# A change to a kernel

A Trainium2 kernel in Tile. Each change is traced through the code before it is run; then its result is given, and at the end why.

## The inputs

From the reference program:

~~~python
D_MODEL = 1024
BATCH = 1
SEQ = 256
DEPTH = 4
N_MIXERS = 3
D_FF = 2816
EPS = 1e-6
D_RNN = D_MODEL
RG_BLOCK = 128
RG_NBLOCKS = D_RNN // RG_BLOCK
RG_CONV = 4
RG_C = 8.0
FOX_HEADS = 16
FOX_HEAD_DIM = D_MODEL // FOX_HEADS
Q_BLOCK = 128
CV_KERNEL = 31
kernel_name = 'hybrid_rglru_fox_conformer_macaron'
~~~

The reference program's inputs, by name, type and shape:

~~~text
x: float32 [1, 256, 1024]
ffn_norm: float32 [4, 2, 1024]
ffn_w_in: float32 [4, 2, 1024, 5632]
ffn_w_out: float32 [4, 2, 2816, 1024]
mix_norm: float32 [4, 1024]
rg_w_in: float32 [2, 1024, 2048]
rg_conv_w: float32 [2, 4, 1024]
rg_conv_b: float32 [2, 1024]
rg_w_a: float32 [2, 8, 128, 128]
rg_b_a: float32 [2, 1024]
rg_w_x: float32 [2, 8, 128, 128]
rg_b_x: float32 [2, 1024]
rg_lambda: float32 [2, 1024]
rg_w_out: float32 [2, 1024, 1024]
fox_w_in: float32 [1, 1024, 3088]
fox_b_f: float32 [1, 16]
fox_q_norm: float32 [1, 64]
fox_k_norm: float32 [1, 64]
fox_w_out: float32 [1, 1024, 1024]
cv_w_in: float32 [1, 1024, 2048]
cv_b_in: float32 [1, 2048]
cv_dw_w: float32 [1, 31, 1024]
cv_dw_b: float32 [1, 1024]
cv_ln_g: float32 [1, 1024]
cv_ln_b: float32 [1, 1024]
cv_w_out: float32 [1, 1024, 1024]
cv_b_out: float32 [1, 1024]
~~~

## The kernel

This version passes the check below. Parts that the changes do not touch are left out, as marked.

~~~python
import numpy as np
import concourse.bass as bass
import concourse.tile as tile
from concourse import bacc as _bacc
from concourse import mybir
from concourse.bass_utils import run_bass_kernel_spmd as _run
from concourse.masks import make_identity
F32 = mybir.dt.float32
F32R = mybir.dt.float32r
I32 = mybir.dt.int32
AF = mybir.ActivationFunctionType
ALU = mybir.AluOpType
AX = mybir.AxisListType.X
PSUM = bass.MemoryType.PSUM
P = 128
D = 1024
KD = D // P
T = 256
TT = T // P
DEPTH = 4
FF = 2816
NF = FF // P
EPS = 1e-6
HEADS = 16
HD = 64
FPAD = 32
CK = 31
RK = 4
PADC = T + CK - 1
PADR = T + RK - 1
NEG = -1.0e30
SHARED = 3
CV_IN = (6, 7)
DVE_TAPS = [(0, 0, CK), (2, 0, CK), (5, 0, CK), (3, 15, 25)]
POOL_TAPS = [(1, 0, CK), (3, 0, 15), (4, 0, CK)]
PE_TAPS = [(3, 25, CK), (6, 0, CK), (7, 0, CK)]
MIXERS = [(i % 3, i // 3) for i in range(DEPTH)]
VEC = {}
# ... lines 39 to 50 left out
NVEC = _off
N_IN = DEPTH * 2 * NF + 2 * 8 + 12 + 8
N_OUT = DEPTH * 2 * NF + DEPTH * KD
class Feed:
    def __init__(self, nc, src, n, width, pool, raw_bufs, part_bufs, tag):
        self.nc, self.src, self.n, self.width = nc, src, n, width
        self.pool, self.raw_bufs, self.part_bufs, self.tag = pool, raw_bufs, part_bufs, tag
        self.raw, self.parts, self.plan, self.pieces = {}, {}, {}, {}
        self.nd = self.ns = self.nu = 0
    def load(self, upto):
        while self.nd < min(upto, self.n):
            t = self.pool.tile([P, self.width], F32, tag=self.tag + "r", bufs=self.raw_bufs,
                               name=f"{self.tag}r{self.nd}")
            for c in self.cuts(self.nd):
                self.nc.sync.dma_start(t[:, c], self.src[self.nd][:, c])
            self.raw[self.nd] = t
            self.nd += 1
    def cuts(self, i):
        n = self.pieces.get(i, 1)
        w = self.width // n
        return [slice(j * w, (j + 1) * w) for j in range(n)]
    def split_steps(self):
# ... lines 73 to 75 left out
        hi, lo = (self.pool.tile([P, self.width], F32R, tag=self.tag + x, bufs=self.part_bufs,
# ... lines 77 to 81 left out
        for c in self.cuts(i):
            if cast == "act":
                nc.scalar.activation(hi[:, c], raw[:, c], AF.Copy)
            else:
                nc.vector.tensor_copy(hi[:, c], raw[:, c])
            rest.tensor_tensor(lo[:, c], raw[:, c], hi[:, c].bitcast(F32), op=ALU.subtract)
            yield
    def split(self, upto):
        while self.ns < min(upto, self.n):
            for _ in self.split_steps():
                pass
    def take(self):
        self.split(self.nu + 1)
        r = self.parts.pop(self.nu)
        self.nu += 1
        return r
    def ahead(self, depth):
        self.split(self.nu + depth)
        self.load(self.ns + self.raw_bufs)
class Trunk:
    def __init__(self, nc, tc, ap, nsub):
        self.nc, self.tc, self.ap, self.nsub = nc, tc, ap, nsub
    def build(self, pools):
        nc = self.nc
        self.const, self.wpool, self.work, self.slab, self.psum = pools
        c = self.const
        self.fin = Feed(nc, self.ap["win"], N_IN, 2 * D, self.wpool, 2, 3, "wi")
        self.fout = Feed(nc, self.ap["wout"], N_OUT, D, self.wpool, 3, 3, "wo")
        self.x = [c.tile([P, 2, T], F32, name=f"x{b}") for b in range(4)]
        self.vec = c.tile([P, NVEC], F32, name="vec")
        nc.sync.dma_start(self.x[0], self.ap["xT"][:, 0:2, :])
        nc.sync.dma_start(self.vec, self.ap["vec"])
        self.fin.pieces[0] = 4
        self.fin.load(1)
        for b in range(1, 4):
            nc.sync.dma_start(self.x[b], self.ap["xT"][:, 2 * b:2 * b + 2, :])
        self.fin.load(2)
        self.fout.load(2)
        self.ident = c.tile([P, P], F32, name="ident")
        make_identity(nc, self.ident)
        self.ones = c.tile([P, P], F32, name="ones")
        nc.gpsimd.memset(self.ones, 1.0)
        self.seq = 0
        self.fin.plan[0] = ("dve", "dve")
        self.fin.pieces[1] = 2
        first = self.fin.split_steps()
        for b in range(4):
            self.prep_hi(b, 0, False)
            next(first)
            self.prep_lo(b, 0)
        for _ in first:
            pass
        self.fin.split(2)
        for b in range(4):
            self.prep_sq(b, 0)
        for s in range(self.nsub):
            l, part = divmod(s, 3)
            last = s == self.nsub - 1
            if part != 1:
                hook = None
                if s == 0:
                    hook = self.setup_lambda()
                elif s + 1 < self.nsub and part == 0 and MIXERS[l][0] == 2:
                    hook = self.conv_setup()
                self.ffn(s, last, hook, 1 if s == 0 else 6)
            else:
                kind, slot = MIXERS[l]
                for i in (2, 3):
                    self.fin.plan[self.fin.nu + i] = ("act", "pool")
                (self.rg, self.fox, self.conv)[kind](s, slot, last)
    def v(self, name, i=None):
        o, n = VEC[name]
        if i is None:
            return self.vec[:, o:o + n]
        return self.vec[:, o + i:o + i + 1]
    def prep_hi(self, b, s, sq=True):
        nc = self.nc
        if b == 0:
            self.xh, self.xl = ([self.work.tile([P, 2, T], F32R, tag=f"x{p}{i}", bufs=1,
                                                name=f"x{p}{s}_{i}") for i in range(4)]
                                for p in "hl")
            self.acc = self.work.tile([P, 2, T], F32, tag="acc", bufs=1, name=f"acc{s}")
        for j in range(2):
            nc.scalar.activation(self.xh[b][:, j], self.x[b][:, j], AF.Copy,
                                 scale=self.v(f"norm{s}", 2 * b + j))
        if sq:
            self.prep_sq(b, s)
    def prep_sq(self, b, s):
        nc = self.nc
        if b == 0:
            nc.scalar.activation(self.acc, self.x[b], AF.Square)
        else:
            sq = self.work.tile([P, 2, T], F32, tag="sq", bufs=2, name=f"sq{s}_{b}")
            nc.scalar.activation(sq, self.x[b], AF.Square)
            nc.gpsimd.tensor_tensor(self.acc, self.acc, sq, op=ALU.add)
    def prep_lo(self, b, s):
        for j in range(2):
            self.nc.vector.scalar_tensor_tensor(self.xl[b][:, j], self.x[b][:, j],
                                                self.v(f"norm{s}", 2 * b + j),
                                                self.xh[b][:, j].bitcast(F32),
                                                op0=ALU.mult, op1=ALU.subtract)
    def pr(self, shape=None):
        self.seq += 1
        return self.psum.tile(shape or [P, 2, T], F32, tag="pr", bufs=3, name=f"pr{self.seq}")
    def st(self, shape):
        self.seq += 1
        return self.psum.tile(shape, F32, tag="st", bufs=1, name=f"st{self.seq}")
    def tmp(self, shape, tag, bufs=1, dt=F32):
        self.seq += 1
        return self.work.tile(shape, dt, tag=tag, bufs=bufs, name=f"{tag}_{self.seq}")
    def rsqrt(self, z, shape, tag, iters=3):
        nc = self.nc
        y = self.tmp(shape, tag + "y")
        t = self.tmp([P, T], "sg", 2)[:, :shape[1]]
        nc.vector.tensor_scalar(y.bitcast(I32), z.bitcast(I32), -0.5, 1597463007.0,
                                op0=ALU.mult, op1=ALU.add)
        for _ in range(iters):
            nc.vector.tensor_tensor(t, z, y, op=ALU.mult)
            nc.vector.scalar_tensor_tensor(t, t, -0.5, y, op0=ALU.mult, op1=ALU.mult)
            nc.vector.scalar_tensor_tensor(y, t, 1.5, y, op0=ALU.add, op1=ALU.mult)
        return y
    def norm_stat(self):
        nc = self.nc
        ps = self.st([P, T])
        for j in range(2):
            nc.tensor.matmul(ps, self.ones, self.acc[:, j], start=(j == 0), stop=(j == 1))
        z = self.tmp([P, T], "h", 2)
        nc.vector.tensor_scalar(z, ps, 1.0 / D, EPS, op0=ALU.mult, op1=ALU.add)
        self.r_b = self.rsqrt(z, [P, T], "r")
    def bcast_cols(self, ps, cols):
        for i, col in enumerate(cols):
            self.nc.tensor.transpose(ps[:, i * P:(i + 1) * P], col.to_broadcast([P, P]), self.ident)
    def rb(self, n):
        return self.r_b[:, None, :].to_broadcast([P, n, T])
    def xk(self, k):
        return self.xh[k // 2][:, k % 2], self.xl[k // 2][:, k % 2]
    def in_steps(self, ps, ahead=2):
        nc = self.nc
        hi, lo = self.fin.take()
        hi = hi.rearrange("p (k j c) -> p k j c", k=KD, j=2)
        lo = lo.rearrange("p (k j c) -> p k j c", k=KD, j=2)
        for k in range(KD):
            xh, xl = self.xk(k)
            for j in range(2):
                for i, (w, m) in enumerate(((hi, xh), (hi, xl), (lo, xh))):
                    nc.tensor.matmul(ps[:, j], w[:, k, j], m,
                                     start=(k == 0 and j == 0 and i == 0),
                                     stop=(k == KD - 1 and i == 2), skip_group_check=True)
            yield
        self.fin.ahead(ahead)
    def in_unit(self, hook=None, at=2, ahead=2):
        ps = self.pr()
        for k, _ in enumerate(self.in_steps(ps, ahead)):
            if hook and k + 1 == at:
                hook()
        return ps
    def bank(self, b):
        self.seq += 1
        return self.psum.tile([P, 2, T], F32, tag=f"o{b}", bufs=1, name=f"o{b}_{self.seq}")
    def open_out(self):
        self.o = [self.bank(b) for b in range(4)]
    def out_mm(self, m, w, y, first, last):
        hi, lo = w
        yh, yl = y
        for i, (wt, mv) in enumerate(((hi, yh), (hi, yl), (lo, yh))):
            self.nc.tensor.matmul(self.o[m // 2][:, m % 2], wt[:, m * P:(m + 1) * P], mv,
                                  start=(first and m % 2 == 0 and i == 0), stop=(last and i == 2),
                                  skip_group_check=True)
    def out_steps(self, y, first, ahead=True):
        w = self.fout.take()
        for m in range(KD):
            self.out_mm(m, w, y, first, False)
            yield
        if ahead:
            self.fout.ahead(2)
    def out_unit(self, y, first, ahead=True):
        for _ in self.out_steps(y, first, ahead):
            pass
    def out_tail(self, ys, s, last, coef, bias=None):
        nc = self.nc
        ws = [self.fout.take() for _ in ys]
        for b in range(4):
            for i, y in enumerate(ys):
                for j in range(2):
                    self.out_mm(2 * b + j, ws[i], y, False, i == len(ys) - 1)
            if bias is None:
                nc.vector.scalar_tensor_tensor(self.x[b], self.o[b], coef, self.x[b],
                                               op0=ALU.mult, op1=ALU.add)
            else:
                for j in range(2):
                    nc.vector.scalar_tensor_tensor(self.x[b][:, j], self.o[b][:, j],
                                                   self.v(bias, 2 * b + j), self.x[b][:, j],
                                                   op0=ALU.add, op1=ALU.add)
            if last:
                nc.sync.dma_start(self.ap["out"][:, 2 * b:2 * b + 2, :], self.x[b])
            else:
                self.prep_hi(b, s + 1)
                if b:
# ... lines 280 to 282 left out
    def y_pair(self):
        self.seq += 1
        return (self.work.tile([P, T], F32R, tag="yh", bufs=4, name=f"yh{self.seq}"),
                self.work.tile([P, T], F32R, tag="yl", bufs=4, name=f"yl{self.seq}"))
    def ffn(self, s, last, hook=None, pace=0):
        nc = self.nc
        ps, ys = {}, {}
        def evac(p):
            gu = self.tmp([P, 2, T], "gu", 2)
            nc.vector.tensor_tensor(gu, ps.pop(p), self.rb(2), op=ALU.mult)
            sg = self.tmp([P, T], "sg", 2)
            nc.scalar.activation(sg, gu[:, 0], AF.Silu)
            h = self.tmp([P, T], "h", 2)
            nc.vector.tensor_tensor(h, sg, gu[:, 1], op=ALU.mult)
            yh, yl = ys[p] = self.y_pair()
            nc.scalar.activation(yh, h, AF.Copy)
            nc.vector.tensor_tensor(yl, h, yh.bitcast(F32), op=ALU.subtract)
        lag = 3
        for p in range(NF):
            ps[p] = self.in_unit(self.norm_stat if p == 1 else None, 1, 0 if p == 1 else 2)
            if p == 1:
                evac(0)
                self.fin.ahead(2)
                evac(1)
                self.fout.ahead(2)
            elif p > 1:
                if p == lag:
                    self.open_out()
                if p >= lag:
                    self.out_unit(ys.pop(p - lag), p == lag)
                evac(p)
            if p > 3 and hook:
                for _ in range(pace):
                    next(hook, None)
        for k in range(NF - lag, NF - 2):
            self.out_unit(ys.pop(k), False)
        self.out_tail([ys.pop(NF - 2), ys.pop(NF - 1)], s, last, 0.5)
    def log_sigmoid(self, z, n):
        nc = self.nc
        a, k, f, e, q, w = (self.tmp([P, TT * HEADS], "ls" + i)[:, :n] for i in "akfeqw")
        ki = self.tmp([P, TT * HEADS], "lsi", dt=I32)[:, :n]
        nc.vector.scalar_tensor_tensor(a, z, -1.0, z, op0=ALU.mult, op1=ALU.max)
        nc.vector.tensor_scalar(a, a, 86.0, None, op0=ALU.min)
# ... lines 326 to 329 left out
        nc.vector.tensor_scalar(ki, k, -8388608.0, 1065353216.0, op0=ALU.mult, op1=ALU.add)
        yield
        nc.scalar.activation(f, f, AF.Tanh, scale=0.5)
        yield
        nc.vector.tensor_scalar(e, f, 1.0, None, op0=ALU.add)
        nc.vector.reciprocal(e, e)
        nc.vector.tensor_scalar(f, f, -1.0, 1.0, op0=ALU.mult, op1=ALU.add)
        nc.vector.tensor_tensor(e, e, f, op=ALU.mult)
        nc.vector.tensor_tensor(e, e, ki.bitcast(F32), op=ALU.mult)
        yield
        nc.vector.tensor_scalar(w, e, 2.0, None, op0=ALU.add)
        nc.vector.reciprocal(w, w)
        nc.vector.tensor_tensor(w, e, w, op=ALU.mult)
        nc.vector.tensor_tensor(q, w, w, op=ALU.mult)
        nc.vector.tensor_scalar(f, q, 1.0 / 17.0, 1.0 / 15.0, op0=ALU.mult, op1=ALU.add)
        yield
        for d in (13.0, 11.0, 9.0, 7.0, 5.0, 3.0, 1.0):
            nc.vector.tensor_tensor(f, f, q, op=ALU.mult)
            nc.vector.tensor_scalar(f, f, 1.0 / d, None, op0=ALU.add)
            yield
        nc.vector.tensor_tensor(f, f, w, op=ALU.mult)
        nc.vector.tensor_scalar(z, z, 0.0, None, op0=ALU.min)
        nc.vector.scalar_tensor_tensor(z, f, -2.0, z, op0=ALU.mult, op1=ALU.add)
    def setup_lambda(self):
        nc = self.nc
        z = self.const.tile([P, 2 * KD], F32, name="lsl")
        nc.vector.tensor_copy(z, self.v("lam"))
        yield from self.log_sigmoid(z, 2 * KD)
        self.c2 = self.const.tile([P, 2 * KD], F32, name="c2")
        self.c4 = self.const.tile([P, 2 * KD], F32, name="c4")
# ... lines 360 to 362 left out
        for s in range(2):
            for nm, lst in (("rba", self.hba), ("rbx", self.hbx)):
                t = self.const.tile([P, KD], F32, name=f"h{nm}{s}")
                nc.vector.tensor_scalar(t, self.v(f"{nm}{s}"), 0.5, None, op0=ALU.mult)
                lst.append(t)
    def slabs(self, n):
        self.seq += 1
        return [self.slab.tile([P, KD * PADC], F32, tag=f"s{i}", bufs=1, name=f"s{i}_{self.seq}")
                for i in range(n)]
    def rg(self, s, slot, last):
        nc = self.nc
        S = self.slabs(6)
# ... lines 375 to 380 left out
        ps = {}
        def lift(j):
            nc.vector.tensor_tensor(up[:, 2 * j:2 * j + 2, RK - 1:], ps.pop(j), self.rb(2),
                                    op=ALU.mult)
        def taps(j):
            for k in range(RK):
                for n in (2 * j, 2 * j + 1):
                    wk = self.v(f"rcw{slot}", k * KD + n)
                    if k == 0:
                        nc.vector.tensor_scalar(uc[:, n], up[:, n, 0:T], wk,
                                                self.v(f"rcb{slot}", n),
                                                op0=ALU.mult, op1=ALU.add)
                    else:
                        nc.vector.scalar_tensor_tensor(uc[:, n], up[:, n, k:k + T], wk, uc[:, n],
                                                       op0=ALU.mult, op1=ALU.add)
        def gates(n):
            pg = self.bank(n % 4)
            for g in range(2):
                nc.tensor.matmul(pg[:, g], wg[:, g, n], uc[:, n], start=True, stop=True)
            nc.scalar.activation(tr[:, n], pg[:, 0], AF.Tanh, scale=0.5,
                                 bias=self.hba[slot][:, n:n + 1])
            nc.scalar.activation(ti[:, n], pg[:, 1], AF.Tanh, scale=0.5,
                                 bias=self.hbx[slot][:, n:n + 1])
        def decay(n):
            i = slot * KD + n
            c2, c4 = self.c2[:, i:i + 1], self.c4[:, i:i + 1]
            nc.scalar.activation(ee[:, n], tr[:, n], AF.Exp, scale=c2, bias=c2)
            nc.scalar.activation(tr[:, n], tr[:, n], AF.Tanh, scale=c4, bias=c4)
        def recip(g):
            n = slice(4 * g, 4 * g + 4)
            nc.vector.tensor_scalar(ee[:, n], ee[:, n], 0.5, 0.5, op0=ALU.mult, op1=ALU.add)
            m = b[:, n]
            nc.vector.scalar_tensor_tensor(m, tr[:, n], 1.0, ee[:, n],
                                           op0=ALU.subtract, op1=ALU.mult)
            nc.vector.scalar_tensor_tensor(ee[:, n], m, 2.0, ee[:, n], op0=ALU.add, op1=ALU.mult)
            nc.vector.scalar_tensor_tensor(uc[:, n], ti[:, n], 1.0, uc[:, n],
                                           op0=ALU.add, op1=ALU.mult)
            nc.gpsimd.tensor_tensor(uc[:, n], uc[:, n], ee[:, n], op=ALU.mult)
            nc.vector.tensor_scalar(ee[:, n], ee[:, n], 2.0, -1.0, op0=ALU.mult, op1=ALU.add)
        gt = v8(S[3])
        def evac_g(j):
            n = slice(2 * j, 2 * j + 2)
            nc.vector.tensor_tensor(gt[:, n], ps.pop(4 + j), self.rb(2), op=ALU.mult)
        def drive(n):
            nc.vector.tensor_tensor(b[:, n], tr[:, n], uc[:, n], op=ALU.mult)
            for i in range(n.start, n.stop):
                nc.vector.tensor_tensor_scan(ti[:, i], ee[:, i], b[:, i], 0.0,
                                             op0=ALU.mult, op1=ALU.add)
        lo4, hi4 = slice(0, 4), slice(4, 8)
        base = self.fin.nu
        for i in (4, 5, 7, 8, 9):
            self.fin.plan[base + i] = ("act", "pool")
        self.fin.plan[base + 6] = ("dve", "pool")
        for i in range(2):
            self.fout.plan[self.fout.nu + i] = ("act", "pool")
        ps[0] = self.in_unit()
        ps[1] = self.in_unit(self.norm_stat)
        lift(0)
        lift(1)
        taps(0)
        ps[2] = self.in_unit()
        taps(1)
        lift(2)
        taps(2)
        ps[3] = self.in_unit()
        lift(3)
        taps(3)
        for n in range(4):
            gates(n)
        for n in range(4):
            decay(n)
        ps[4] = self.in_unit()
        recip(0)
        for n in range(4, 8):
            gates(n)
        for n in range(4, 8):
            decay(n)
        ps[5] = self.in_unit()
        evac_g(0)
        recip(1)
        for n in (lo4, hi4):
            nc.scalar.activation(tr[:, n], tr[:, n], AF.Sqrt, scale=-1.0)
        self.fout.ahead(2)
        ps[6] = self.in_unit()
        evac_g(1)
        drive(lo4)
        nc.scalar.activation(gt[:, lo4], gt[:, lo4], AF.Gelu_apprx_tanh)
        ps[7] = self.in_unit()
        evac_g(2)
        ys = {}
# ... lines 471 to 475 left out
        def rest():
            drive(hi4)
            evac_g(3)
            nc.scalar.activation(gt[:, hi4], gt[:, hi4], AF.Gelu_apprx_tanh)
# ... lines 480 to 483 left out
        def a(n):
            if n < KD:
                first(n)
        def b(n):
            if n < KD:
                yh, _ = ys[n] = self.y_pair()
                cast(n, yh)
        def c(n):
            if n < KD:
                yh, yl = ys[n]
                src = rest(n)
                nc.vector.tensor_tensor(yl, src, yh.bitcast(F32), op=ALU.subtract)
# ... lines 496 to 514 left out
    def fox(self, s, slot, last):
        nc = self.nc
        S = self.slabs(6)
# ... lines 518 to 521 left out
        nbv = lambda h: nbt[(h % 8) // 4][:, (h % 4) * 3 * P:(h % 4 + 1) * 3 * P]
# ... lines 523 to 530 left out
        mask, tri = carve(12, 3 * P), carve(15, P)
# ... lines 532 to 543 left out
        rows = self.tmp([P, 2, T], "sq", 2)
# ... lines 545 to 550 left out
        def v_unit(c, hook=None):
# ... lines 552 to 554 left out
            for i in range(2):
                k = 2 * c + i
                xh, xl = self.xk(k)
                for tt in range(TT):
                    for hf in range(2):
                        dst = ob[2 * tt + hf].rearrange("p a b -> p (a b)")
                        for n, (a, w) in enumerate(((xh, hi), (xl, hi), (xh, lo))):
                            nc.tensor.matmul(dst, a[:, tt * P:(tt + 1) * P],
                                             w[:, i, hf * 512:(hf + 1) * 512],
                                             start=(k == 0 and n == 0),
                                             stop=(k == KD - 1 and n == 2))
                    if hook and i == 0 and tt == 0:
                        hook()
            self.fin.ahead(2)
        r_tok = self.tmp([P, TT], "rtok")
        r2 = self.tmp([P, TT], "r2")
        def token_rsqrt():
            ps = self.pr()
            for tt in range(TT):
                nc.tensor.transpose(ps[:, 0, tt * P:(tt + 1) * P], self.r_b[:, tt * P:(tt + 1) * P],
                                    self.ident)
            nc.vector.tensor_copy(r_tok, ps[:, 0, ::P])
            nc.vector.tensor_tensor(r2, r_tok, r_tok, op=ALU.mult)
        def forget_mm():
            ps = fps[0] = self.st([P, T])
            for k in range(KD):
                xh, xl = self.xk(k)
                for i, (w, m) in enumerate(((wfh, xh), (wfh, xl), (wfl, xh))):
                    nc.tensor.matmul(ps[:FPAD], w[:, k], m, start=(k == 0 and i == 0),
                                     stop=(k == KD - 1 and i == 2))
        def forget_turn():
            nc.vector.tensor_tensor(rows[:FPAD, 0], fps[0][:FPAD], self.r_b[:FPAD], op=ALU.mult)
            ps = self.st([P, TT, P])
            for tt in range(TT):
                nc.tensor.transpose(ps[:, tt], rows[:, 0, tt * P:(tt + 1) * P], self.ident)
            nc.vector.tensor_tensor(lg, ps[:, :, :HEADS],
                                    self.v("bf")[:, None, :].to_broadcast([P, TT, HEADS]),
                                    op=ALU.add)
            for _ in self.log_sigmoid(lg.rearrange("p a b -> p (a b)"), TT * HEADS):
                pass
        fps = {}
        cum = self.tmp([P, TT, HEADS], "cum")
        ncum = self.tmp([P, TT, HEADS], "ncum")
        def cumsum():
            ps = self.st([P, TT, HEADS])
            nc.tensor.matmul(ps[:, 0], tri, lg[:, 0], start=True, stop=True)
            nc.tensor.matmul(ps[:, 1], tri, lg[:, 1], start=True, stop=False)
            nc.tensor.matmul(ps[:, 1], self.ones, lg[:, 0], start=False, stop=True)
            nc.vector.tensor_copy(cum, ps)
            nc.vector.tensor_scalar(ncum, ps, -1.0, None, op0=ALU.mult)
        def bias_head(h, ps):
            self.bcast_cols(ps, [ncum[:, t, h:h + 1] for t in range(TT)])
            dst = nbv(h)
            nc.vector.scalar_tensor_tensor(dst[:, :P], ps[:, :P], cum[:, 0, h:h + 1], mask[:, :P],
                                           op0=ALU.add, op1=ALU.add)
            nc.vector.scalar_tensor_tensor(dst[:, P:], ps[:, :T], cum[:, 1, h:h + 1], mask[:, P:],
                                           op0=ALU.add, op1=ALU.add)
        sqs, stp, rqk = {}, {}, {}
        def qk_evac(b, ps):
            sq = sqs[b] = self.tmp([P, 2, T], "gu", 2)
            nc.scalar.activation(sq, ps, AF.Square)
            nc.scalar.activation(q[:, b], ps[:, 0], AF.Copy, scale=q8)
            nc.scalar.activation(kk[:, b], ps[:, 1], AF.Copy, scale=self.v("kg", 0))
        def qk_stat(b):
            if b % 4 == 0:
                stp[b // 4] = self.st([P, 2, T])
            nc.tensor.matmul(stp[b // 4][:FPAD], hsel[:, b % 4], sqs.pop(b),
                             start=(b % 4 == 0), stop=(b % 4 == 3))
        def qk_turn(g):
            nc.scalar.copy(rows[:FPAD], stp.pop(g)[:FPAD])
            ps = self.st([P, 2 * TT, P])
            for i in range(2 * TT):
                nc.tensor.transpose(ps[:, i], rows[:, i // TT, (i % TT) * P:(i % TT + 1) * P],
                                    self.ident)
            z = self.tmp([P, 2, TT, 8], "qz")
            nc.vector.tensor_tensor(z, ps[:, :, :8].rearrange("p (j t) h -> p j t h", j=2),
                                    r2[:, None, :, None].to_broadcast([P, 2, TT, 8]), op=ALU.mult)
            nc.vector.tensor_scalar(z, z, 1.0 / HD, EPS, op0=ALU.mult, op1=ALU.add)
            y = self.rsqrt(z.rearrange("p j t h -> p (j t h)"), [P, 32], "qk")
            r = rqk[g] = self.tmp([P, 2, TT, 8], "rqk", 2)
            nc.vector.tensor_tensor(r, y.rearrange("p (j t h) -> p j t h", j=2, t=TT),
                                    r_tok[:, None, :, None].to_broadcast([P, 2, TT, 8]),
                                    op=ALU.mult)
        def k_norm(g, banks):
            wides = []
            for i in range(4):
                wide = nbt[i % 2][:, 12 * P:14 * P] if i < 2 else sqw[i - 2]
                nc.vector.tensor_copy(
                    wide.rearrange("p (t h d) -> p t h d", t=TT, h=2),
                    rqk[g][:, 1, :, 2 * i:2 * i + 2, None].to_broadcast([P, TT, 2, HD]))
                wides.append(wide)
            for i in range(4):
                for tt in range(TT):
                    nc.tensor.transpose(banks[i][:, tt * P:(tt + 1) * P],
                                        wides[i][:, tt * P:(tt + 1) * P], self.ident)
                nc.vector.tensor_tensor(kk[:, 4 * g + i], kk[:, 4 * g + i], banks[i], op=ALU.mult)
        sqw = [nbt[i][:, 14 * P:16 * P] for i in range(2)]
        pb, pts, ops_, ys = {}, {}, {}, {}
        def flat(tag, w):
            if tag == "pr":
                return self.pr([P, w])
            self.seq += 1
            return self.psum.tile([P, w], F32, tag=tag, bufs=1, name=f"{tag}_{self.seq}")
        def scores(h, tag):
            b, hh = divmod(h, 2)
            rows = slice(hh * HD, (hh + 1) * HD)
            ps = flat(tag, 3 * P)
            nc.tensor.matmul(ps[:, :P], q[rows, b, :P], kk[rows, b, :P], start=True, stop=True)
            nc.tensor.matmul(ps[:, P:], q[rows, b, P:], kk[rows, b, :], start=True, stop=True)
            sc = scb[h % 2]
            nm, den, inv = (self.tmp([P, TT], t, 2) for t in ("nm", "den", "inv"))
            for tt, sl in ((0, slice(0, P)), (1, slice(P, 3 * P))):
                nc.vector.scalar_tensor_tensor(sc[:, sl], ps[:, sl],
                                               rqk[b // 4][:, 0, tt, h % 8:h % 8 + 1],
                                               nbv(h)[:, sl], op0=ALU.mult, op1=ALU.add)
                nc.vector.tensor_reduce(nm[:, tt:tt + 1], sc[:, sl], axis=AX, op=ALU.max,
                                        negate=True)
                nc.scalar.activation(sc[:, sl], sc[:, sl], AF.Exp, bias=nm[:, tt:tt + 1],
                                     accum_out=den[:, tt:tt + 1])
# ... lines 674 to 678 left out
        def turn(h, tag):
            ps = flat(tag, 3 * P)
            sc = pb.pop(h)
            for i in range(3):
                nc.tensor.transpose(ps[:, i * P:(i + 1) * P], sc[:, i * P:(i + 1) * P], self.ident)
            t = pts[h] = ptb[h % 2]
            nc.scalar.copy(t, ps)
        def pv(h, tag):
            b, hh = divmod(h, 2)
            rows = slice(hh * HD, (hh + 1) * HD)
            if hh == 0:
                ops_[b] = flat(tag, T)
            ps = ops_[b]
            t = pts.pop(h)
            nc.tensor.matmul(ps[rows, :], v_sb[:, 0, h * HD:(h + 1) * HD], t[:, :T],
                             start=True, stop=False, skip_group_check=True)
            nc.tensor.matmul(ps[rows, P:], v_sb[:, 1, h * HD:(h + 1) * HD], t[:, T:],
                             start=False, stop=True, skip_group_check=True)
            if hh == 1:
                ops_.pop(b)
                yh, yl = ys[b] = self.y_pair()
                nc.scalar.activation(yh, ps, AF.Copy)
                nc.vector.tensor_tensor(yl, ps, yh.bitcast(F32), op=ALU.subtract)
        base = self.fin.nu
        for i in (10, 11, 12, 13):
            self.fin.plan[base + i] = ("act", "pool")
        for i in range(KD):
            self.fout.plan[self.fout.nu + i] = ("act", "pool")
        v_unit(0)
        v_unit(1, self.norm_stat)
        forget_mm()
        v_unit(2)
        token_rsqrt()
        forget_turn()
        v_unit(3)
        for tt in range(TT):
            for hf in range(2):
                nc.scalar.activation(v_sb[:, tt, hf * 512:(hf + 1) * 512],
                                     ob[2 * tt + hf].rearrange("p a b -> p (a b)"), AF.Copy,
                                     scale=r_tok[:, tt:tt + 1])
        for b in range(6):
            ps = self.in_unit()
            qk_evac(b, ps)
            if b == 0:
                cumsum()
            else:
                qk_stat(b - 1)
            if 1 <= b <= 4:
                for h in (2 * b - 2, 2 * b - 1):
                    bias_head(h, flat(f"o{h % 2}", T))
            if b == 3:
                self.fout.ahead(2)
            if b == 4:
                qk_turn(0)
            if b == 5:
                k_norm(0, [flat(f"o{i}", T) for i in range(4)])
        def pump(gen, n):
            for _ in range(n):
                if next(gen, gen) is gen:
                    return
        def heads(h0, tags, gen, n, ahead):
            for i in range(10):
                if i < 8:
                    scores(h0 + i, tags[i % 2])
                pump(gen, n)
                if 1 <= i < 9:
                    turn(h0 + i - 1, tags[2])
                if ahead and i % 2 and i > 1:
                    two = self.pr()
                    for j in range(2):
                        bias_head(h0 + 8 + i - 3 + j, two[:, j])
                if i >= 2:
                    pv(h0 + i - 2, tags[3])
            for _ in gen:
                pass
        def late_qk():
            for b in (6, 7):
                ps = self.pr()
                yield from self.in_steps(ps)
                qk_evac(b, ps)
                qk_stat(b - 1)
            yield
            qk_stat(7)
            yield
            qk_turn(1)
        heads(0, ("o0", "o1", "o2", "o3"), late_qk(), 2, True)
        self.open_out()
        self.out_unit(ys.pop(0), True)
        k_norm(1, [self.pr([P, T]) for _ in range(2)] * 2)
        def early_out():
            for k in (1, 2, 3):
                yield from self.out_steps(ys.pop(k), False)
        heads(8, ("pr", "pr", "pr", "pr"), early_out(), 2, False)
        for k in range(4, 6):
            self.out_unit(ys.pop(k), False)
        self.out_tail([ys.pop(6), ys.pop(7)], s, last, 1.0)
    def conv_setup(self):
        self.cs = self.slabs(6)
        per = KD * PADC // P
        self.dg = {}
        for n, k0, k1 in PE_TAPS:
            for k in range(k0, k1):
                i, j = divmod(len(self.dg), per)
                t = self.dg[n, k] = self.cs[2 + i][:, j * P:(j + 1) * P]
                self.nc.gpsimd.tensor_tensor(t, self.ident,
                                             self.v("cdw", k * KD + n).to_broadcast([P, P]),
                                             op=ALU.mult)
                yield
        self.hp = self.cs[0].rearrange("p (n t) -> p n t", n=KD)
        self.nc.gpsimd.memset(self.hp[:, :, 0:CK - 1], 0.0)
    def conv(self, s, slot, last):
        nc = self.nc
        hp = self.hp
        cv = self.cs[1][:, :KD * T].rearrange("p (n t) -> p n t", n=KD)
        ps = {}
        def evac(n):
            t = self.tmp([P, 2, T], "gu", 2)
            nc.vector.tensor_tensor(t, ps.pop(n), self.rb(2), op=ALU.mult)
            sg = self.tmp([P, T], "sg", 2)
            nc.scalar.activation(sg, t[:, 1], AF.Sigmoid, bias=self.v("cbin", KD + n))
            nc.vector.scalar_tensor_tensor(hp[:, n, CK - 1:], t[:, 0], self.v("cbin", n), sg,
                                           op0=ALU.add, op1=ALU.mult)
        w = lambda n, k: self.v("cdw", k * KD + n)
        done, pend, pcs = {}, [], {}
        def dve_taps():
            left = [[n, k0, list(range(k0, k1))] for n, k0, k1 in DVE_TAPS]
            turn = 0
            while left:
                turn = 1 - turn if len(left) > 1 else 0
                n, k0, ks = left[turn]
                k = ks.pop(0)
# ... lines 810 to 815 left out
                if not ks:
                    left.pop(turn)
                yield n, not ks
        def pool_taps():
            for n, k0, k1 in POOL_TAPS:
                for k in range(k0, k1):
                    dst = cv[:, n] if k == k0 else self.tmp([P, T], "h", 2)
                    nc.scalar.activation(dst, hp[:, n, k:k + T], AF.Copy, scale=w(n, k))
                    if k > k0:
                        nc.gpsimd.tensor_tensor(cv[:, n], cv[:, n], dst, op=ALU.add)
                    yield n, k == k1 - 1
        def pe_taps():
            for n, k0, k1 in PE_TAPS:
                pc = pcs[n] = self.pr([P, T])
                for k in range(k0, k1):
                    nc.tensor.matmul(pc, self.dg[n, k], hp[:, n, k:k + T], start=(k == k0),
                                     stop=(k == k1 - 1))
                    yield n, k == k1 - 1
        gd, gp, ge = dve_taps(), pool_taps(), pe_taps()
        def run(gen, n):
            out, any_ = [], False
            for _ in range(n):
                r = next(gen, None)
                if r is None:
                    break
                any_ = True
                if r[1]:
                    out.append(r[0])
            return out if any_ else None
        todo, shared = [], [0]
        def note(got):
            for i, tiles in enumerate(got):
                for n in tiles or ():
                    if n != SHARED:
                        todo.append((n, pcs[n] if i == 1 else None))
                        continue
                    shared[0] += 1
                    if shared[0] == 3:
                        nc.vector.tensor_tensor(cv[:, n], cv[:, n], pcs[n], op=ALU.add)
                        todo.append((n, None))
        base = self.fin.nu
        for i in (8, 9):
            self.fin.plan[base + i] = ("act", "pool")
        self.fout.split(self.fout.nu + 2)
        ps[0] = self.in_unit()
        ps[1] = self.in_unit(self.norm_stat)
        evac(0)
        evac(1)
        for n in range(2, KD):
            ps[n] = self.in_unit(ahead=2 if n < 6 else 0)
            got = [run(gp, CV_IN[1]), None, run(gd, CV_IN[0] if n > 2 else 0)]
            evac(n)
            note(got)
        note([run(gp, 4), run(ge, 12), run(gd, 6)])
        cps = self.bank(1)[:, 0]
        nc.tensor.matmul(cps, self.ones, cv[:, 1], start=True, stop=True)
        cb = self.tmp([P, T], "rb")
        nc.scalar.mul(cb, cps, 1.0 / P)
        st = self.bank(2)
        nst = [0]
        def centre(n, src=None):
            src = cv[:, n] if src is None else src
            nc.vector.scalar_tensor_tensor(cv[:, n], src, self.v("cdb", n), cb,
                                           op0=ALU.add, op1=ALU.subtract)
            sq = self.tmp([P, T], "sg", 2)
            nc.scalar.activation(sq, cv[:, n], AF.Square)
            pend.append((cv[:, n], sq))
        def stats(keep):
            while len(pend) > keep:
                for i, t in enumerate(pend.pop(0)):
                    nc.tensor.matmul(st[:, i], self.ones, t, start=(nst[0] == 0 and i == 0),
                                     stop=(nst[0] == KD - 1), skip_group_check=True)
                nst[0] += 1
        while True:
            got = [run(gp, 4), run(ge, 6), run(gd, 6)]
            for n, src in todo:
# ... lines 892 to 898 left out
        m2, z, mr = (self.tmp([P, T], *t) for t in (("gu", 2), ("h", 2), ("rb",)))
        nc.scalar.activation(m2, st[:, 0], AF.Square)
        nc.vector.scalar_tensor_tensor(z, st[:, 1], float(D), m2, op0=ALU.mult, op1=ALU.subtract)
        nc.vector.tensor_scalar(z, z, 1.0 / D ** 2, EPS, op0=ALU.mult, op1=ALU.add)
        rs = self.rsqrt(z, [P, T], "r")
        nc.vector.scalar_tensor_tensor(mr, st[:, 0], 1.0 / D, rs, op0=ALU.mult, op1=ALU.mult)
        ys = {}
        def scale(n):
            eng = nc.gpsimd if n in (3, 5, 7) else nc.vector
            eng.tensor_tensor(cv[:, n], cv[:, n], rs, op=ALU.mult)
            eng.tensor_tensor(cv[:, n], cv[:, n], mr, op=ALU.subtract)
        def act(n, yh):
            nc.scalar.activation(cv[:, n], cv[:, n], AF.Silu, scale=self.v("clg", n),
                                 bias=self.v("clb", n))
            nc.scalar.activation(yh, cv[:, n], AF.Copy)
        self.finish((scale, act, lambda n: cv[:, n]), ys, s, last, 1.0, "cbo",
                    late={1: lambda: self.fin.ahead(1), 4: lambda: self.fin.ahead(2)})
def build(nsub=3 * DEPTH):
    nc = _bacc.Bacc("TRN2", target_bir_lowering=False, num_devices=1)
    ap = {}
    for name, shape in (("xT", [P, KD, T]), ("vec", [P, NVEC]), ("win", [N_IN, P, 2 * D]),
                        ("wout", [N_OUT, P, D]), ("wg", [2, P, 2, KD, P]), ("wf", [P, KD, FPAD])):
        ap[name] = nc.dram_tensor(name, shape, F32, kind="ExternalInput").ap()
    ap["out"] = nc.dram_tensor("out_0_dram", [P, KD, T], F32, kind="ExternalOutput").ap()
    with tile.TileContext(nc) as tc:
        with tc.manual_schedule():
            with tc.tile_pool(name="const", bufs=1) as const, \
                    tc.tile_pool(name="wpool", bufs=1) as wpool, \
                    tc.tile_pool(name="work", bufs=1) as work, \
                    tc.tile_pool(name="slab", bufs=1) as slab, \
                    tc.tile_pool(name="psum", bufs=1, space=PSUM) as psum:
                Trunk(nc, tc, ap, nsub).build((const, wpool, work, slab, psum))
    return nc
def _col(a):
    return a.reshape(-1, P).T
def pack(x, ffn_norm, ffn_w_in, ffn_w_out, mix_norm, rg_w_in, rg_conv_w, rg_conv_b, rg_w_a, rg_b_a,
# ... lines 935 to 940 left out
    def put(name, a):
        off, n = VEC[name]
        vec[:, off:off + n] = a
    def pairs(w, n):
        return w.reshape(KD, P, 2, n, P).transpose(3, 1, 0, 2, 4)
    for l in range(DEPTH):
        kind, slot = MIXERS[l]
# ... lines 948 to 978 left out
    put("qg", np.tile(fox_q_norm[0], 2)[:, None])
    put("kg", np.tile(fox_k_norm[0], 2)[:, None])
# ... lines 981 to 992 left out
def kernel(**inputs):
    inputs = {k: np.asarray(v) for k, v in inputs.items()}
    nc = build()
    r = _run(nc, [dict(zip(("xT", "vec", "win", "wout", "wg", "wf"), pack(**inputs)))], core_ids=[0])
    out = np.asarray(r.results[0]["out_0_dram"])
    return np.ascontiguousarray(out.transpose(2, 1, 0).reshape(1, T, D))
~~~

## The check

Each version is built for the chip and then run in the instruction-level simulator with its race detector on. The run must end, and the outputs must be finite and agree with the reference within bounds. A version can fail by a data race, a semaphore race, a deadlock, NaN or inf, wrong values, a read of memory that it has not written, or a refusal by the build. The simulator fills memory that was never written with NaN and refuses most reads of bytes that still belong to an earlier tile. Tile gives a tile its slot at its first write; tiles of one tag take their slots in the order in which the code first writes them, while other ready work may be reordered; a deadlock over slots is found when the kernel is built. The race detector takes semaphore waits and drains, with what follows from them, as order. Queue order serves between TensorE's matmuls and transposes, except in the row-tile case below; on another engine it does not order a compute instruction's write after an earlier compute instruction's read, whatever the distance. It also counts as data races, when nothing orders them, two engines on one PSUM bank and 32-partition quadrant, reads included; two matmuls from different row tiles of one tiling mode into one bank and quadrant; and two Pool instructions in which different Q7 cores both read or both write the same 16 partitions, the cores being counted from each operand's start partition. A wait on an engine's compute instruction covers its earlier compute instructions. Most reads of SBUF or PSUM bytes last written under another tensor's name are refused, padding included.

## Change 1, to the kernel above

~~~diff
--- before.py
+++ after.py
@@ -128,15 +128,16 @@
         for b in range(4):
             self.prep_hi(b, 0, False)
             next(first)
+            self.prep_sq(b, 0, True)
             self.prep_lo(b, 0)
         for _ in first:
             pass
         self.fin.split(2)
-        for b in range(4):
-            self.prep_sq(b, 0)
         for s in range(self.nsub):
             l, part = divmod(s, 3)
             last = s == self.nsub - 1
+            for i in (2, 3):
+                self.fin.plan[self.fin.nu + i] = ("act", "pool")
             if part != 1:
                 hook = None
                 if s == 0:
@@ -146,8 +147,6 @@
                 self.ffn(s, last, hook, 1 if s == 0 else 6)
             else:
                 kind, slot = MIXERS[l]
-                for i in (2, 3):
-                    self.fin.plan[self.fin.nu + i] = ("act", "pool")
                 (self.rg, self.fox, self.conv)[kind](s, slot, last)
     def v(self, name, i=None):
         o, n = VEC[name]
@@ -166,13 +165,16 @@
                                  scale=self.v(f"norm{s}", 2 * b + j))
         if sq:
             self.prep_sq(b, s)
-    def prep_sq(self, b, s):
-        nc = self.nc
-        if b == 0:
-            nc.scalar.activation(self.acc, self.x[b], AF.Square)
+    def prep_sq(self, b, s, pool=False):
+        nc = self.nc
+        sq = self.acc
+        if b:
+            sq = self.work.tile([P, 2, T], F32, tag="sq", bufs=2, name=f"sq{s}_{b}")
+        if pool:
+            nc.gpsimd.tensor_tensor(sq, self.x[b], self.x[b], op=ALU.mult)
         else:
-            sq = self.work.tile([P, 2, T], F32, tag="sq", bufs=2, name=f"sq{s}_{b}")
             nc.scalar.activation(sq, self.x[b], AF.Square)
+        if b:
             nc.gpsimd.tensor_tensor(self.acc, self.acc, sq, op=ALU.add)
     def prep_lo(self, b, s):
         for j in range(2):
@@ -208,6 +210,9 @@
         z = self.tmp([P, T], "h", 2)
         nc.vector.tensor_scalar(z, ps, 1.0 / D, EPS, op0=ALU.mult, op1=ALU.add)
         self.r_b = self.rsqrt(z, [P, T], "r")
+    def norm_start(self):
+        self.fin.ahead(2)
+        self.norm_stat()
     def bcast_cols(self, ps, cols):
         for i, col in enumerate(cols):
             self.nc.tensor.transpose(ps[:, i * P:(i + 1) * P], col.to_broadcast([P, P]), self.ident)
@@ -299,10 +304,9 @@
             nc.vector.tensor_tensor(yl, h, yh.bitcast(F32), op=ALU.subtract)
         lag = 3
         for p in range(NF):
-            ps[p] = self.in_unit(self.norm_stat if p == 1 else None, 1, 0 if p == 1 else 2)
+            ps[p] = self.in_unit(self.norm_start if p == 1 else None, 5 if s == 0 else 1)
             if p == 1:
                 evac(0)
-                self.fin.ahead(2)
                 evac(1)
                 self.fout.ahead(2)
             elif p > 1:
@@ -434,7 +438,7 @@
         for i in range(2):
             self.fout.plan[self.fout.nu + i] = ("act", "pool")
         ps[0] = self.in_unit()
-        ps[1] = self.in_unit(self.norm_stat)
+        ps[1] = self.in_unit(self.norm_start, 1)
         lift(0)
         lift(1)
         taps(0)
@@ -444,6 +448,7 @@
         taps(2)
         ps[3] = self.in_unit()
         lift(3)
+        self.fin.ahead(3)
         taps(3)
         for n in range(4):
             gates(n)
@@ -602,13 +607,15 @@
             nc.tensor.matmul(ps[:, 1], self.ones, lg[:, 0], start=False, stop=True)
             nc.vector.tensor_copy(cum, ps)
             nc.vector.tensor_scalar(ncum, ps, -1.0, None, op0=ALU.mult)
-        def bias_head(h, ps):
-            self.bcast_cols(ps, [ncum[:, t, h:h + 1] for t in range(TT)])
-            dst = nbv(h)
-            nc.vector.scalar_tensor_tensor(dst[:, :P], ps[:, :P], cum[:, 0, h:h + 1], mask[:, :P],
-                                           op0=ALU.add, op1=ALU.add)
-            nc.vector.scalar_tensor_tensor(dst[:, P:], ps[:, :T], cum[:, 1, h:h + 1], mask[:, P:],
-                                           op0=ALU.add, op1=ALU.add)
+        def bias_pair(h0, bank):
+            for j in range(2):
+                self.bcast_cols(bank[:, j], [ncum[:, t, h0 + j:h0 + j + 1] for t in range(TT)])
+            for j in range(2):
+                h, ps, dst = h0 + j, bank[:, j], nbv(h0 + j)
+                nc.vector.scalar_tensor_tensor(dst[:, :P], ps[:, :P], cum[:, 0, h:h + 1],
+                                               mask[:, :P], op0=ALU.add, op1=ALU.add)
+                nc.vector.scalar_tensor_tensor(dst[:, P:], ps[:, :T], cum[:, 1, h:h + 1],
+                                               mask[:, P:], op0=ALU.add, op1=ALU.add)
         sqs, stp, rqk = {}, {}, {}
         def qk_evac(b, ps):
             sq = sqs[b] = self.tmp([P, 2, T], "gu", 2)
@@ -620,8 +627,9 @@
                 stp[b // 4] = self.st([P, 2, T])
             nc.tensor.matmul(stp[b // 4][:FPAD], hsel[:, b % 4], sqs.pop(b),
                              start=(b % 4 == 0), stop=(b % 4 == 3))
+        def qk_rows(g):
+            nc.scalar.copy(rows[:FPAD], stp.pop(g)[:FPAD])
         def qk_turn(g):
-            nc.scalar.copy(rows[:FPAD], stp.pop(g)[:FPAD])
             ps = self.st([P, 2 * TT, P])
             for i in range(2 * TT):
                 nc.tensor.transpose(ps[:, i], rows[:, i // TT, (i % TT) * P:(i % TT + 1) * P],
@@ -724,13 +732,13 @@
             else:
                 qk_stat(b - 1)
             if 1 <= b <= 4:
-                for h in (2 * b - 2, 2 * b - 1):
-                    bias_head(h, flat(f"o{h % 2}", T))
+                bias_pair(2 * b - 2, self.bank(b % 2))
             if b == 3:
                 self.fout.ahead(2)
             if b == 4:
+                qk_rows(0)
+            if b == 5:
                 qk_turn(0)
-            if b == 5:
                 k_norm(0, [flat(f"o{i}", T) for i in range(4)])
         def pump(gen, n):
             for _ in range(n):
@@ -744,9 +752,7 @@
                 if 1 <= i < 9:
                     turn(h0 + i - 1, tags[2])
                 if ahead and i % 2 and i > 1:
-                    two = self.pr()
-                    for j in range(2):
-                        bias_head(h0 + 8 + i - 3 + j, two[:, j])
+                    bias_pair(h0 + 8 + i - 3, self.pr())
                 if i >= 2:
                     pv(h0 + i - 2, tags[3])
             for _ in gen:
@@ -757,9 +763,10 @@
                 yield from self.in_steps(ps)
                 qk_evac(b, ps)
                 qk_stat(b - 1)
-            yield
             qk_stat(7)
-            yield
+            qk_rows(1)
+            for _ in range(4):
+                yield
             qk_turn(1)
         heads(0, ("o0", "o1", "o2", "o3"), late_qk(), 2, True)
         self.open_out()
@@ -858,7 +865,7 @@
             self.fin.plan[base + i] = ("act", "pool")
         self.fout.split(self.fout.nu + 2)
         ps[0] = self.in_unit()
-        ps[1] = self.in_unit(self.norm_stat)
+        ps[1] = self.in_unit(self.norm_start, 1)
         evac(0)
         evac(1)
         for n in range(2, KD):
~~~

### Trace

1. The diff in order.
   - Prologue: `prep_sq(b, 0, True)` moves into the first loop, on Pool (`acc`, tag `sq`, bufs 2).
   - `self.fin.plan` for `nu+2` and `nu+3` is now set for every sublayer.
   - `prep_sq` gains a Pool multiply.
   - `norm_start` = `fin.ahead(2)` then `norm_stat` (tags `wir`, the hi/lo part tags, `st`, `h` and, through `rsqrt`, `ry` and `sg`).
   - `ffn`: unit 1 uses `norm_start`, at 5 for s = 0, else 1.
   - `rg`: `norm_start`, plus `self.fin.ahead(3)` after `lift(3)`.
   - `fox`: `bias_head` becomes `bias_pair` on one bank (`o0`/`o1`, later `pr`).
   - `qk_turn` is split: `qk_rows(g)` copies `stp` to `rows`, and `qk_turn(g)` transposes. In the loop, rows(0) is at b = 4 and turn(0) at b = 5 (tag `st`, bufs 1).
   - `late_qk`: `qk_stat(7)` and `qk_rows(1)` come together, then four yields, then `qk_turn(1)`.
   - `conv`: `norm_start` at 1.

2. Prologue squares. Does `acc` exist and hold data first? `prep_hi(0, 0, False)` creates `self.acc` before `prep_sq(0, 0, True)` writes it with `nc.gpsimd.tensor_tensor(sq, self.x[b], self.x[b], op=ALU.mult)`. `x[b]` comes from a DMA that Tile orders. All operands are F32 in SBUF, start at partition 0 and span 128 partitions, so each Q7 core keeps its own 16 partitions. For b = 1, 2, 3 the `sq` slots are 0, 1, 0; the b = 3 write follows the b = 1 add, its only reader. Closed.

3. Plans. `("act", "pool")` gives an ACT copy into hi and a Pool subtract into lo, all in SBUF. At s = 0 the keys are 2 and 3, and `fin.split(2)` left ns = 2, so both are still unsplit. The way `split_steps` fetches the plan is partly left out; the same values are already used for mixers. Closed on the printed lines.

4. `norm_start` inside unit 1. Does splitting ahead in mid-unit take a slot still being read? Parts have 3 slots. `take()` made nu = 2, so `ahead(2)` calls `split(4)`. Unit 2 has slot 2 and unit 3 wants slot 0, held by unit 0, whose matmuls are all issued. Unit 1 keeps slot 1 for its remaining k. Then `load(6)`: raw 4 uses raw 2's slot and raw 5 uses raw 3's, both with their split already written. The closing `ahead(2)` adds nothing. The same count holds for rg and conv from their bases. The statistic itself reads `acc`, finished before, and `evac(0)` comes after unit 1, so `r_b` exists even with at = 5. Closed.

5. `rg`, `ahead(3)` after unit 3: nu = base+4, so split reaches base+7, meaning units 4, 5 and 6. Three slots are needed; unit 6 takes the slot of unit 3, which is fully issued. Keys base+4, 5 and 6 are planned before this. Closed.

6. `bias_pair`. A `bank` is [P, 2, T] F32 = 2048 bytes, one bank. b = 1, 2, 3, 4 use `o1`, `o0`, `o1`, `o0`. Four transposes fill columns 0-127, 128-255 and the same in the second half, with no accumulation; then DVE reads. Pair h0 = 0 writes `nbv(0)` and `nbv(1)`. In `heads(0, ...)`, i = 3 writes heads 8 and 9 over heads 0 and 1, whose scores were issued at i = 0 and 1; i = 9 writes 14 and 15 after scores 6 and 7. `ncum` is written by `cumsum` at b = 0. Closed.

7. Split of `qk_turn`, first group. Which tiles of tag `st` (one slot) are live at b = 5? The source order is:
   - b = 1: `qk_stat(0)`, 0 % 4 == 0, `stp[0] = self.st([P, 2, T])`, first matmul.
   - b = 2, 3, 4: `qk_stat(1)`, `qk_stat(2)`, `qk_stat(3)`; the last has stop.
   - b = 4: `qk_rows(0)` copies `stp[0]` to `rows[:FPAD]` and pops it. The slot can now be released.
   - b = 5: the `else` branch runs `qk_stat(b - 1)` = `qk_stat(4)`. 4 % 4 == 0, so `stp[1] = self.st([P, 2, T])`, and its start matmul writes it. The slot belongs to `stp[1]`.
   - b = 5, later: `qk_turn(0)` runs `ps = self.st([P, 2 * TT, P])` and transposes `rows` into it. This tile needs the same single slot.

8. Can `stp[1]` be released before that transpose? Its remaining accessors are `qk_stat(5)` and `qk_stat(6)` and `qk_stat(7)` in `late_qk`, then `nc.scalar.copy(rows[:FPAD], stp.pop(g)[:FPAD])` in `qk_rows(1)`. All lie in `heads(0, ...)`, after b = 5. The release depends on all of them. On TensorE the blocked transposes stand ahead of those matmuls under `manual_schedule`.

9. Could reordering of ready work break this? `qk_rows(1)` overwrites `rows`, which the transposes of `qk_turn(0)` must read first. So transpose waits for the release of `stp[1]`, the release waits for the copy of group 1, and the copy waits for the transpose. That is a closed cycle even without queue order. Before the change, `qk_turn(0)` stood at b = 4, ahead of `qk_stat(4)`, and no tile of `st` was then open.

10. Second group. Pumps 1 to 8 run unit 6 and 9 to 16 unit 7; pump 17 does `qk_stat(6)`, `qk_stat(7)` and `qk_rows(1)`; 18 to 20 yield; the final drain reaches `qk_turn(1)`. There `stp[1]` is popped with no `st` tile opened after it, so this half is sound, as is `k_norm(1, ...)` reading `rqk[1]` afterwards.

11. Conv with `norm_start` at 1: parts as in step 4, and `st` holds only the norm statistic there. Nothing further is found.

12. Weighing. The prologue, weight feed and bias pairs close. The one fault is certain on every schedule: with bufs = 1 on tag `st`, `qk_turn(0)` asks for the slot while the accumulation `stp[1]` opened by `qk_stat(4)` is unfinished. A deadlock over slots is found when the kernel is built, so the forecast is a deadlock at build, before any value is computed.

Verdict before the run: it deadlocks (chance of passing: 3 in 100).

### Result

The version deadlocked.

~~~text
DeadlockException: Deadlock detected!
Tile st442_8249 (needed by I-8250, InstMatmult from kernel.py::635) is waiting for a slot of tag 'st' of pool 'psum' (bufs=1); all of that tag's slots are held by st441_8247.
Tile wir88_8452 (needed by I-8453, InstDMACopy from kernel.py::65) is waiting for a slot of tag 'wir' of pool 'wpool' (bufs=2); all of that tag's slots are held by wir86_8171, wir87_8241.
If the tiles on a line above must be live at the same time, raise bufs= for their tag or give some of them another tag.
  line 1002, in kernel: nc = build()
  line 930, in build: with tile.TileContext(nc) as tc:
~~~

## Trying a fix

Steps 7 to 9 found it: `st442_8249` is the `ps` of `qk_turn(0)`, and `st441_8247`, holding the one `st` slot, is `stp[1]` from `qk_stat(4)`. `wir88` waits likely only behind that stall. A repair must place the turn before `qk_stat(4)`.

~~~diff
--- before.py
+++ after.py
@@ -728,4 +728,6 @@
             ps = self.in_unit()
             qk_evac(b, ps)
+            if b == 5:
+                qk_turn(0)
             if b == 0:
                 cumsum()
@@ -739,5 +741,4 @@
                 qk_rows(0)
             if b == 5:
-                qk_turn(0)
                 k_norm(0, [flat(f"o{i}", T) for i in range(4)])
         def pump(gen, n):
~~~

At b = 5 the turn now opens and drains its `st` tile before `qk_stat(4)` opens `stp[1]`, and unit 5 still lies between `qk_rows(0)` and the transposes. `sqs[4]` and `sqs[5]` fill the two `gu` slots meanwhile, but the turn needs no `gu` tile. `rqk[0]` still precedes `k_norm(0)`. The remaining risk is a fault elsewhere in the change that the failed build hid, such as one in the weight feed; the counts there close. Chance of passing: 90 in 100.

The patched version passed the check.

The run confirms the new place of `qk_turn(0)`, and the `wir88` wait is gone too; no chip ran the patched version. The patch cures the fault and keeps the split. `qk_stat(4)` waits until DVE has read the turn's tile, as it did before change 1. "must place the turn before `qk_stat(4)`" is too strong: `self.bank(2)`, tag `o2`, has no printed use there until `k_norm` and could hold the turn instead.

## Why change 1 failed

The rule comes from the check's description and the message: a tile waits at its first write until a slot of its tag is free, and a slot comes free only after the holder's last use. On a tag with one slot, no tile may open between another's first write and last use if a use still to come waits for it. Before the change `qk_rows` and `qk_turn` were one step at b = 4, so the turn's tile was opened and read, in code order, before `qk_stat(4)` opened `stp[1]`.

On a chip. The build stops while the instructions are being ordered, so no program exists and nothing reaches a chip.

The trace in hindsight. The forecast was right. Step 7 decided it, by listing the `st` tiles in source order; steps 8 and 9 hold as well. In step 4, `load(6)` brings in raw 5 alone, since the `ahead(2)` that closed unit 0 had already called `load(5)`. Step 10 is loose: `stp[1]` is popped in `qk_rows(1)`, and in change 1 the tile of `qk_turn(0)` is opened after `stp[1]`; what makes the second half sound is that `qk_turn(1)` opens its tile after that pop. Step 3 leaned on left-out lines of `split_steps`, step 11 on a partly printed `conv`. The patched version keeps the prologue, feed, bias-pair and conv edits, which settles those doubts for the check. The trace did not foresee the `wir` line.

To carry over. When a step that opens a tile is moved, list every tile of that tag in source order and check that each can get a slot: where all slots are held at its first write, some holder's remaining uses must not wait for it.
